# A change to a kernel

A Trainium2 kernel in raw Bass. Each change is traced through the code before it is run; then its result is given, and at the end why.

## The inputs

From the reference program:

~~~python
D_MODEL = 1024
BATCH = 1
SEQ = 128
DEPTH = 2
DEC_BATCH = 1
DEC_SEQ = 256
PAST_LEN = 128
GRID_W = 64
N_MIXERS = 2
N_A_LAYERS = (DEPTH + 1) // 2
N_B_LAYERS = DEPTH // 2
A_HEAD_DIM = 64
A_HEADS = D_MODEL // A_HEAD_DIM
A_KV_HEADS = 4
B_HEAD_DIM = 64
B_HEADS = D_MODEL // (2 * B_HEAD_DIM)
N_EXPERTS = 16
N_GROUPS = 4
EXPERTS_PER_GROUP = N_EXPERTS // N_GROUPS
TOP_K = 2
D_EXPERT = 512
N_MOD = 6
ROPE_THETA = 10000.0
Q_BLOCK = 128
EPS = 1e-6
kernel_name = 'hybrid_diffusion_gqa_diffattn_grouped_moe_step'
_drawn_inputs = setup_inputs
def setup_inputs(seed: int = 0) -> dict:
    key = jax.random.key(seed)
    ks = jax.random.split(key, 32)
    f32 = jnp.float32
    nrm = lambda k, shape, s: jax.random.normal(k, shape, f32) * s
    D = D_MODEL
    return {
        'x_prompt': nrm(ks[0], (BATCH, SEQ, D), 1.0),
        'x_sample': nrm(ks[1], (DEC_BATCH, DEC_SEQ, D), 1.0),
        'cache_k_a': nrm(ks[2], (DEC_BATCH, N_A_LAYERS, PAST_LEN, A_KV_HEADS, A_HEAD_DIM), 1.0),
        'cache_v_a': nrm(ks[3], (DEC_BATCH, N_A_LAYERS, PAST_LEN, A_KV_HEADS, A_HEAD_DIM), 1.0),
        'cache_k_b': nrm(ks[4], (DEC_BATCH, N_B_LAYERS, PAST_LEN, B_HEADS, 2, B_HEAD_DIM), 1.0),
        'cache_v_b': nrm(ks[5], (DEC_BATCH, N_B_LAYERS, PAST_LEN, B_HEADS, 2 * B_HEAD_DIM), 1.0),
        'c': nrm(ks[6], (DEC_BATCH, D), 1.0),
        'c_ctx': nrm(ks[7], (D,), 1.0),
        'w_mod': nrm(ks[8], (DEPTH, D, N_MOD * D), 0.5 * D ** -0.5),
        'b_mod': nrm(ks[9], (DEPTH, N_MOD * D), 0.02),
        'g_attn': 1.0 + nrm(ks[10], (DEPTH, D), 0.02),
        'g_ffn': 1.0 + nrm(ks[11], (DEPTH, D), 0.02),
        'w_qkv_a': nrm(ks[12], (N_A_LAYERS, D, (A_HEADS + 2 * A_KV_HEADS) * A_HEAD_DIM), D ** -0.5),
        'w_o_a': nrm(ks[13], (N_A_LAYERS, A_HEADS * A_HEAD_DIM, D), (A_HEADS * A_HEAD_DIM) ** -0.5),
        'g_q_a': 1.0 + nrm(ks[14], (N_A_LAYERS, A_HEAD_DIM), 0.02),
        'g_k_a': 1.0 + nrm(ks[15], (N_A_LAYERS, A_HEAD_DIM), 0.02),
        'w_qkv_b': nrm(ks[16], (N_B_LAYERS, D, 3 * D), D ** -0.5),
        'w_o_b': nrm(ks[17], (N_B_LAYERS, D, D), D ** -0.5),
        'lam_q1': nrm(ks[18], (N_B_LAYERS, B_HEAD_DIM), 0.1),
        'lam_k1': nrm(ks[19], (N_B_LAYERS, B_HEAD_DIM), 0.1),
        'lam_q2': nrm(ks[20], (N_B_LAYERS, B_HEAD_DIM), 0.1),
        'lam_k2': nrm(ks[21], (N_B_LAYERS, B_HEAD_DIM), 0.1),
        'g_sub_b': 1.0 + nrm(ks[22], (N_B_LAYERS, 2 * B_HEAD_DIM), 0.02),
        'w_router': nrm(ks[23], (D, N_EXPERTS), D ** -0.5),
        'b_router': nrm(ks[24], (N_EXPERTS,), 0.01),
        'w_gate': nrm(ks[25], (DEPTH, N_EXPERTS, D, D_EXPERT), D ** -0.5),
        'w_up': nrm(ks[26], (DEPTH, N_EXPERTS, D, D_EXPERT), D ** -0.5),
        'w_down': nrm(ks[27], (DEPTH, N_EXPERTS, D_EXPERT, D), D_EXPERT ** -0.5),
        'g_final': 1.0 + nrm(ks[28], (D,), 0.02),
    }
def setup_inputs(seed=0):
    import zlib
    import numpy as np
    out = dict(_drawn_inputs(seed))
    spreads = {}
    factors = {'g_attn': 2.943,
     'g_q_a': 8.0,
     'g_k_a': 3.014,
     'lam_q2': 2.893,
     'lam_k2': 2.685,
     'g_sub_b': 25.651,
     'g_final': 7.495,
     'cache_k_a': 8.0,
     'cache_v_a': 8.0,
     'cache_k_b': 8.0,
     'cache_v_b': 8.0}
    for name, (base, spread) in spreads.items():
        noise = np.random.default_rng([zlib.crc32(name.encode()), seed]).standard_normal(out[name].shape)
        drawn = base * np.exp(spread * noise) if base else spread * noise
        out[name] = __import__('jax').numpy.asarray(drawn.astype(out[name].dtype))
    for name, factor in factors.items():
        out[name] = (out[name] * factor).astype(out[name].dtype)
    return out
~~~

## The kernel

This version passes the check below. Parts that the changes do not touch are left out, as marked.

~~~python
from contextlib import ExitStack
import numpy as np
import concourse.bass as bass
from concourse import mybir
F32 = mybir.dt.float32
I32 = mybir.dt.int32
ALU = mybir.AluOpType
ACT = mybir.ActivationFunctionType
X = mybir.AxisListType.X
P = 128
D = 1024
NT = 3
KC = D // P
# ... lines 14 to 19 left out
TILES = E + XT
# ... lines 21 to 23 left out
NSLOT = 6
N_MOD = 6
C_ID, C_UP, C_ONE = 0, 128, 256
C_COS, C_SIN = 384, 512
C_HALF, C_REVE, C_REVG, C_THR = 640, 641, 657, 661
C_N = 666
# ... lines 30 to 53 left out
def hybrid_step_kernel(nc, t_):
    with ExitStack() as ctx:
        def sb(name, shape, dt=F32):
            return ctx.enter_context(nc.sbuf_tensor(name, shape, dt))
        sems = {}
        def S(name):
            if name not in sems:
                sems[name] = ctx.enter_context(nc.semaphore(name))
            return sems[name]
# ... lines 63 to 73 left out
        def at(name, l, n):
            if name.endswith("_more"):
                return tile_sem(name, l), n
            return S(name), n + (FIRST[name] if l == 1 else 0)
# ... lines 78 to 83 left out
        gate_bc = sb("gate_bc", [P, 2, D])
        cf = sb("cf", [P, C_N])
        ci = sb("ci", [P, 12 + 2 * TILES], I32)
        modsb = sb("modsb", [P, 12, P])
        cs = sb("cs", [P, KC, 32])
        cvec = sb("cvec", [P, 2, KC])
        gcol = sb("gcol", [P, 2, KC])
        colp = sb("colp", [P, 2, 2, KC])
        a1 = sb("a1", [P, 2, KC])
# ... lines 93 to 95 left out
        rope_qk = sb("rope_qk", [P, 2, 2, 2, 64])
        gsub = sb("gsub", [P, P])
        small = sb("small", [P, 16])
# ... lines 99 to 106 stand in the diff
        tick = sb("tick", [1, TILES])
        lst = sb("lst", [P, 2 * TILES], I32)
        gi = sb("gi", [P, 2 * TILES], I32)
        PS = ctx.enter_context(nc.psum_tensor("PS", [P, 8, 512], F32))
        ident = cf[:, C_ID:C_ID + P]
        upper = cf[:, C_UP:C_UP + P]
        ones = cf[:, C_ONE:C_ONE + P]
        W_R1, W_R2, W_R3, W_V, W_KT, W_P, W_SQ = 0, 3072, 6144, 9216, 13312, 17408, 18944
# ... lines 115 to 117 left out
        hT = r1.rearrange("p (k n) -> p k n", k=KC)
        qT = r1.rearrange("p (k n) -> p k n", k=KC)
        xn = r2.rearrange("p (t n) -> p t n", t=NT)
        q = xn
        k_ = r3.rearrange("p (t n) -> p t n", t=NT)
# ... lines 123 to 126 left out
        pr_ = work[:, W_P:W_P + 1536].rearrange("p (i m n) -> p i m n", i=2, m=2)
        gate_flat = gate_bc[:].rearrange("p a b -> p (a b)")
        ptt = gate_flat[:, 0:1536].rearrange("p (i m n) -> p i m n", i=2, m=2)
# ... lines 130 to 135 left out
        gbc = work[:, W_V:W_V + 1024]
        junk = [work[:, W_R2 + 1024 * t:W_R2 + 1024 * (t + 1)] for t in range(NT)]
        hTr = work[:, W_V + 1024:W_V + 3072].rearrange("p (i b n) -> p i b n", i=2, b=2)
        sbc = work[:, W_KT:W_KT + 4096].rearrange("p (v m n) -> p v m n", v=2, m=2)
# ... lines 140 to 143 left out
        sg = work[:, W_X + 2048:W_X + 2560].rearrange("p (b n) -> p b n", b=2)
        hE = work[:, W_X + 2560:W_X + 3072].rearrange("p (b n) -> p b n", b=2)
        hTt = work[:, W_X + 3072:W_X + 3584].rearrange("p (b c n) -> p b c n", b=2, c=2)
# ... lines 147 to 153 stand in the diff
            jobs, n = [], 0
            def add(kind, l, j):
                nonlocal n
                jobs.append((kind, l, j, n % NSLOT, n // NSLOT))
                n += 1
            for j in range(4):
                add("mod", 0, j)
            for j in range(3):
# ... lines 162 to 171 stand in the diff
        place = {}
        for kind, l, j, s, _u in jobs:
            place[(kind, l, j)] = (s, uses[s])
# ... lines 175 to 178 left out
        jobs_b = [("qkv", 1, j) for j in range(6)] + [("wo", 1, j) for j in range(2)]
        for n, (kind, l, j) in enumerate(jobs_b):
# ... lines 181 to 192 left out
        def _(sp):
            freed = [None] * NSLOT
            def load(kind, l, j):
# ... lines 196 to 200 left out
                sp.dma_start(ring[:, s, :].rearrange("p (k n) -> p k n", k=KC), chunk_src(src, j)).then_inc(w_ready[s], 16)
            def expert(l, e, par):
                for m, w in enumerate((t_["w_gate"], t_["w_up"], t_["w_down"])):
                    s = 3 * par + m
                    src = w[l, bass.ds(e, 1)]
# ... lines 206 to 210 left out
            def experts(l):
                for par in range(2):
                    for m, s, a in expert(l, par, par):
                        sp.wait_ge(*freed[s])
                        sp.dma_start(a["dst"], a["src"]).then_inc(w_ready[s], 16)
                with sp.Fori(1, E // 2) as i:
                    for par in range(2):
                        for m, s, a in expert(l, 2 * i + par, par):
                            sp.wait_ge(*at("gu_main" if m < 2 else "down_main", l, 2 * i + (par - 1)))
# ... lines 220 to 229 stand in the diff
        def _(pool):
            def bc(ap1d):
                return ap1d.partition_broadcast(P)
            pool.memset(cs[:], 0.0).then_inc(S("cs_zero"), 1)
            for l in range(2):
                pool.dma_start(mod_d[l], t_["b_mod"][l].partition_broadcast(2)).then_inc(S("mod_bias"), 32)
            pool.memset(work[:, W_R3:W_X], 0.0).then_inc(S("work_zero"), 1)
            for l in range(2):
                pool.dma_start(gcol[:, l, :], t_["g_attn"][l].rearrange("(p k) -> p k", k=KC)).then_inc(S("ld_par"), 16)
            pool.dma_start(gqk[:, 0, :], bc(t_["g_q_a"][0])).then_inc(S("ld_par"), 16)
            pool.dma_start(gqk[:, 1, :], bc(t_["g_k_a"][0])).then_inc(S("ld_par"), 16)
            pool.dma_start(gsub[:], bc(t_["g_sub_b"][0])).then_inc(S("ld_par"), 16)
            for i, n in enumerate(("lam_q1", "lam_k1", "lam_q2", "lam_k2")):
                pool.dma_start(lamv[:, i, :], bc(t_[n][0])).then_inc(S("ld_par"), 16)
            pool.dma_start(wr[:], t_["w_router"].rearrange("(p k) e -> p k e", k=KC)).then_inc(S("ld_par"), 16)
            pool.dma_start(br[:], bc(t_["b_router"])).then_inc(S("ld_par"), 16)
            pool.wait_ge(S("ld_const"), 32)
            for l in range(2):
                pool.dma_start(list_ds[l].rearrange("(p c) w -> p (c w)", p=CAP), ci[0:CAP, 12:]).then_inc(S("list_init"), 16)
            def mod_store(l, part):
                lo, hi = (0, 4) if part == 0 else (4, 12)
                pool.wait_ge(S("mod_bias"), 64)
                pool.wait_ge(*at("mod_sb", l, hi))
                for vec in range(2):
                    pool.dma_start(mod_d[l, vec].rearrange("(n g c) -> g n c", g=4, c=P)[:, lo:hi, :],
                                   modsb[vec:P:32, lo:hi, :], accum_op=ALU.add).then_inc(S("mod_stored"), 16)
            def mod_cols(l):
                pool.wait_ge(*at("mod_stored", l, 32 if l == 0 else 64))
                for vec in range(2):
                    pool.dma_start(colp[:, vec, :, :],
                                   mod_d[l, vec, 0:2 * D].rearrange("(m p k) -> p m k", m=2, k=KC)).then_inc(S("ld_cols"), 16)
            def row_bc(dst, l, vec, m, sem):
                pool.dma_start(dst, bc(mod_d[l, vec, m * D:(m + 1) * D])).then_inc(S(sem), 16)
# ... lines 263 to 269 left out
            def states(l):
                n = 256 if l == 0 else 1024
                pool.wait_ge(*at("qkv_copied", l, 9 if l == 0 else 18))
                pool.dma_start(t_[f"state_v{l}"], v[:, 0, 0:n]).then_inc(S("state_out"), 16)
                if l == 0:
                    pool.wait_ge(*at("qk_ready", 0, 1))
                pool.dma_start(t_[f"state_k{l}"], k_[:, 0, 0:n]).then_inc(S("state_out"), 16)
            def ffn_rows(l):
                pool.wait_ge(*at("o_done", l, 24))
                for vec in range(2):
                    row_bc(gate_bc[:, vec, :], l, vec, 2, "ld_gate_attn")
                pool.dma_start(gbc, bc(t_["g_ffn"][l])).then_inc(S("ld_rows"), 16)
                for vec in range(2):
# ... lines 283 to 289 stand in the diff
                pool.wait_ge(*at("rows_ready", l, 1))
                pool.wait_ge(S("list_init"), 32)
                for k in range(2 * NT):
                    pool.indirect_dma_start(list_ds[l], bass.IndirectOffsetOnAxis(ap=rti[:, k:k + 1], axis=0),
                                            ci[:, 2 * k:2 * k + 2], None).then_inc(S("listed"), 16)
# ... lines 295 to 331 left out
                    gathered(e - 2)
                gathered(E - 2)
# ... lines 334 to 339 stand in the diff
                pool.wait_ge(*at("tiles_done", l, 1))
                for_each_more(scatter, tile_sem("scattered_more", l))
                pool.wait_ge(*at("scattered", l, 16 * E))
                for t in range(NT):
                    pool.dma_start(yk[:, t::NT, :].rearrange("p k (h n) -> p k h n", h=2),
                                   y_ds[l].rearrange("(k t p h) n -> t p k h n", k=2, p=P, h=2)[t]).then_inc(S(f"ld_y{t}"), 16)
            mod_store(0, 0)
            mod_cols(0)
            cache(0)
# ... lines 349 to 358 stand in the diff
            cache(1)
            states(1)
            ffn_rows(1)
            moe_dmas(1)
            pool.dma_start(ubuf, bc(t_["g_final"])).then_inc(S("ld_gf"), 16)
            for t in range(NT):
                pool.wait_ge(S("y_ready"), t + 1)
                dst = t_["y_prompt"] if t == 0 else t_["y_sample"][P * (t - 1):P * t, :]
# ... lines 367 to 374 stand in the diff
            return slice(0, P) if t == 0 else slice(P, 4 * P)
        QK_BANK = (1, 3, 5, 6)
# ... lines 377 to 387 left out
        def _(pe):
# ... lines 389 to 393 left out
            def mod_slot(l, j):
                s = slot_ready("mod", l, j)
                if l == 0 and j == 0:
                    pe.wait_ge(S("cs_ready"), 1)
                if j or l:
                    pe.wait_ge(*at("mod_sb", l, j))
                for k in range(KC):
                    for g in range(4):
# ... lines 402 to 411 stand in the diff
            def project(l, kind, nslots, lhs, ready, then=None):
                for j in range(nslots):
                    s = slot_ready(kind, l, j)
                    for t in range(NT):
# ... lines 416 to 418 left out
                        else:
                            pe.wait_ge(*at(f"{kind}_copied", l, n - NT + 1))
                        for k in range(KC):
                            mm = pe.matmul(PS[:, 2 * t, :], lhs[:, k, P * t:P * (t + 1)], ring[:, s, 512 * k:512 * (k + 1)],
                                           start=(k == 0), stop=(k == KC - 1))
                        mm.then_inc(S(f"{kind}_done"), 1)
                        if then and j == nslots - 1 and t:
# ... lines 426 to 431 stand in the diff
            def qk_transposes(l):
                pe.wait_ge(*at("ld_cache", l, 32))
                for n, (what, b, a, cnt) in enumerate(qk_groups(l)):
# ... lines 435 to 442 left out
                    for c in range(cnt):
                        i = a + c
                        if what == "k":
                            src = kc[:, P * i:P * (i + 1)] if b == 3 else k_[:, b, P * i:P * (i + 1)]
                        else:
                            src = q[:, b, P * i:P * (i + 1)]
                        tr = pe.transpose(PS[:, QK_BANK[n % 4], P * c:P * (c + 1)], src, ident)
                    tr.then_inc(S("qk_turned"), 1)
            def scores(l, i):
                t, pr = steps[i]
                nk = P * len(blocks_of(t))
# ... lines 454 to 460 left out
                for m in range(2):
                    mm = pe.matmul(PS[:, 2 * (i % 2) + m, 0:nk], qT[64 * m:64 * m + 64, pr, P * t:P * (t + 1)],
                                   kT[64 * m:64 * m + 64, pr // 4 if l == 0 else pr, kcols(t)], start=True, stop=True)
                mm.then_inc(S("s_done"), 1)
# ... lines 465 to 477 stand in the diff
                bl = blocks_of(t)
                pe.wait_ge(*at("pT_act", l, i + 1))
                if l == 0:
                    pe.wait_ge(*at("pT_dve", l, i + 1))
                if i or l:
                    pe.wait_ge(*at("o_copied", l, i))
                for m in range(2 if l == 0 else 1):
                    for c, b in enumerate(bl):
                        if l == 0:
                            g = 2 * (pr // 4) + m
                            out, vals = PS[:, 6, 64 * m:64 * m + 64], v[:, b, 64 * g:64 * g + 64]
                        else:
                            out, vals = PS[:, 6, 0:P], v[:, b, P * pr:P * (pr + 1)]
                        mm = pe.matmul(out, ptt[:, i % 2, m, P * c:P * (c + 1)], vals, start=(c == 0), stop=(c == len(bl) - 1))
# ... lines 492 to 506 stand in the diff
                    pe.wait_ge(*(at("o_copied", 0, 8 * (t + 1)) if l == 0 else (S("o_ready"), t + 1)))
                    for c in range(4):
                        tr = pe.transpose(PS[:, g, P * c:P * (c + 1)], q[:, t, 4 * half + c::KC], ident)
                    tr.then_inc(S("o_turned"), 1)
# ... lines 511 to 515 left out
            def logits(l, t):
                pe.wait_ge(*at("h_ready", l, t + 1))
                B = (1, 3) if t % 2 == 0 else (5, 7)
# ... lines 519 to 521 left out
                for half in range(2):
# ... lines 523 to 525 left out
                    tr.then_inc(S("hr_turned"), 1)
# ... lines 527 to 541 left out
            def experts(l):
# ... lines 543 to 605 left out
                    expert(i, 0)
                    expert(i, 1)
# ... lines 608 to 631 stand in the diff
            chain = [0]
            def link(ins):
                chain[0] += 1
                ins.then_inc(S("dve_chain"), 1)
                dve.wait_ge(S("dve_chain"), chain[0])
            def done(ins, sem, n):
                sem = S(sem) if isinstance(sem, str) else sem
                ins.then_inc(sem, 1)
                dve.wait_ge(sem, n)
            roots = [0]
            def rstd(n, inv_n, o=0):
                roots[0] += 1
# ... lines 644 to 654 stand in the diff
                for vec in range(2):
# ... lines 656 to 670 stand in the diff
                    for t in range(2):
                        cos, sin = (cf[:, o + 64 * t:o + 64 * (t + 1)] for o in (C_COS, C_SIN))
# ... lines 673 to 676 left out
                        for f in range(2):
                            ins = dve.tensor_tensor(o4[:, :, f, :], s4[:, :, f, :], g4[:, :, 1 - f, :], ALU.mult)
# ... lines 679 to 719 left out
            def evac_group(l, n, what, b, a, cnt, copy):
                src = PS[:, QK_BANK[n % 4], 0:P * cnt].rearrange("p (c n) -> p c n", c=cnt)
                dst = (kT if what == "k" else qT)[:, a:a + cnt, P * b:P * (b + 1)]
# ... lines 723 to 728 left out
            def row_max(l, i):
                t, pr = steps[i]
                nk = P * len(blocks_of(t))
                dve.wait_ge(*at("s_done", l, i + 1))
                dve.tensor_reduce(nm[:, i % 2, :], PS[:, 2 * (i % 2):2 * (i % 2) + 2, 0:nk], X, ALU.max,
                                  negate=True).then_inc(S("nm_ready"), 1)
# ... lines 735 to 761 stand in the diff
            def sub_norm(t):
                dve.wait_ge(S("o_squared"), 8 * (t + 1))
                rstd(8, 1.0 / P, 8 * t)
                for h in range(8):
                    ins = dve.scalar_tensor_tensor(q[:, t, P * h:P * (h + 1)], q[:, t, P * h:P * (h + 1)],
                                                   rs[:, 8 * t + h:8 * t + h + 1], gsub[:], ALU.mult, ALU.mult)
# ... lines 768 to 780 stand in the diff
                dve.wait_ge(*at("state_out", l, 32))
                for g in range(0, 6, 2):
                    dve.wait_ge(*at("o_turned", l, g + 1))
                    dve.tensor_copy(oT[:, 0:4, P * (g // 2):P * (g // 2 + 1)],
# ... lines 785 to 794 stand in the diff
                        done(dve.tensor_tensor(tmp2[:, 0:512], PS[:, 2 * t, :], gate_bc[:, min(t, 1), 512 * j:512 * (j + 1)],
                                               ALU.mult), *at("wo_copied", l, n + 1))
# ... lines 797 to 800 left out
            def norm_ffn(l, t):
                dve.wait_ge(*at("sq_ffn", l, t + 1))
                rstd(1, 1.0 / D, t)
                vec = min(t, 1)
# ... lines 805 to 893 left out
            def experts(l):
# ... lines 895 to 934 left out
                take_x(0, 512)
                with dve.Fori(0, E - 2) as e:
# ... lines 937 to 955 stand in the diff
                link(dve.tensor_reduce(small[:, i:i + 1], lamv[:, 2 * i, :], X, ALU.add))
            dve.tensor_scalar(gsub[:], gsub[:], 1.0 - lam0, None, ALU.mult).then_inc(S("lam_dots"), 1)
# ... lines 958 to 963 left out
            attention(0)
            oT_even(0)
# ... lines 966 to 975 stand in the diff
            oT_even(1)
# ... lines 977 to 1002 stand in the diff
                act.wait_ge(S("a1_ready" if l == 0 else "a1_ready_b"), 1)
                for g in range(1, 6, 2):
                    t = g // 2
                    vec = min(t, 1)
                    act.wait_ge(*at("xn_turned", l, g + 1))
                    for c in range(4):
                        ins = act.activation(hT[:, 4 + c, P * t:P * (t + 1)], PS[:, g, P * c:P * (c + 1)], ACT.Identity,
                                             scale=a1[:, vec, 4 + c:5 + c], bias=colp[:, vec, 0, 4 + c:5 + c])
                    ins.then_inc(S("hT_act"), 1)
            def take_qkv(l, js):
                for j in js:
                    for t in range(NT):
                        act.wait_ge(*at("qkv_done", l, NT * j + t + 1))
                        src = PS[:, 2 * t, :]
# ... lines 1017 to 1028 left out
                        ins.then_inc(S("qkv_copied"), 1)
            def square_heads(name, src, nh, o, copied):
                act.wait_ge(S("qkv_copied"), copied)
                for t in range(NT):
                    n = nh * 64
                    act.activation(sqb[:, o + n * t:o + n * (t + 1)], src[:, t, 0:n], ACT.Square).then_inc(S(name), 1)
            def qk_odd(l):
                for n, (what, b, a, cnt) in enumerate(qk_groups(l)):
                    if n % 2 == 1:
                        act.wait_ge(*at("qk_turned", l, n + 1))
                        src = PS[:, QK_BANK[n % 4], 0:P * cnt].rearrange("p (c n) -> p c n", c=cnt)
                        act.copy((kT if what == "k" else qT)[:, a:a + cnt, P * b:P * (b + 1)], src).then_inc(S("qkT_act"), 1)
            def exps(l, i):
                t, pr = steps[i]
                nk = P * len(blocks_of(t))
# ... lines 1044 to 1053 stand in the diff
                nk = P * len(blocks_of(t))
                m = 1 if l == 0 else 0
# ... lines 1056 to 1062 stand in the diff
                if i >= 2:
                    act.wait_ge(S("o_squared"), i - 1)
                act.activation(sqo[:, i % 2, :], q[:, t, P * pr:P * (pr + 1)], ACT.Square,
                               accum_out=ss[:, 8 * t + pr:8 * t + pr + 1]).then_inc(S("o_squared"), 1)
# ... lines 1067 to 1085 stand in the diff
                act.wait_ge(*at("state_out", l, 32))
                for g in range(1, 6, 2):
                    act.wait_ge(*at("o_turned", l, g + 1))
                    act.copy(oT[:, 4:8, P * (g // 2):P * (g // 2 + 1)],
                             PS[:, g, :].rearrange("p (c n) -> p c n", c=4)).then_inc(S("oT_act"), 1)
            def route(l):
                for t in range(NT):
                    act.wait_ge(*at("x_attn", l, NT + t + 1))
                    act.activation(junk[t], x[:, t, :], ACT.Square, accum_out=ss[:, t:t + 1]).then_inc(S("sq_ffn"), 1)
# ... lines 1095 to 1098 left out
                    act.copy(hTr[:, t % 2, 1, :], PS[:, 3 if t % 2 == 0 else 7, :]).then_inc(S("hr_act"), 1)
                act.wait_ge(*at("lg_ready", l, 1))
                act.activation(R(48, 48), R(48, 48), ACT.Sigmoid).then_inc(S("sig_ready"), 1)
            def experts(l):
# ... lines 1103 to 1128 left out
                        take_y(0, (e - 1) * 512, e)
                expert(0, first=True)
                with act.Fori(1, E) as e:
# ... lines 1132 to 1159 stand in the diff
                    root(48)
# ... lines 1161 to 1180 stand in the diff
_OUTS = [("y_prompt", (128, 1024)), ("y_sample", (256, 1024)), ("state_k0", (128, 256)), ("state_v0", (128, 256)),
         ("state_k1", (128, 1024)), ("state_v1", (128, 1024))]
def kernel(**inputs):
# ... lines 1184 to 1187 left out
    cf, ci = shape_constants()
# ... lines 1189 to 1198 left out
~~~

## The check

Each version is built for the chip and then run in the instruction-level simulator with its race detector on. The run must end, and the outputs must be finite and agree with the reference within bounds. A version can fail by a data race, a semaphore race, a deadlock, NaN or inf, wrong values, a read of memory that it has not written, or a refusal by the build. The simulator fills memory that was never written with NaN and refuses most reads of bytes that still belong to an earlier tile. The race detector takes semaphore waits and drains, with what follows from them, as order. Queue order serves between TensorE's matmuls and transposes, except in the row-tile case below; on another engine it does not order a compute instruction's write after an earlier compute instruction's read, whatever the distance. It also counts as data races, when nothing orders them, two engines on one PSUM bank and 32-partition quadrant, reads included; two matmuls from different row tiles of one tiling mode into one bank and quadrant; and two Pool instructions in which different Q7 cores both read or both write the same 16 partitions, the cores being counted from each operand's start partition. A wait on an engine's compute instruction covers its earlier compute instructions. Most reads of SBUF or PSUM bytes last written under another tensor's name are refused, padding included.

## Change 1, to the kernel above

~~~diff
--- before.py
+++ after.py
@@ -99,8 +99,8 @@
         ss = sb("ss", [P, 64])
         rs = sb("rs", [P, 64])
         nm = sb("nm", [P, 2, 2])
-        sm = sb("sm", [P, 2, 2])
-        rsm = sb("rsm", [P, 2, 2])
+        sm = sb("sm", [P, 4, 2])
+        rsm = sb("rsm", [P, 4, 2])
         work = sb("work", [P, 19456])
         rti = sb("rti", [P, 6], I32)
         nxi = sb("nxi", [P, E + 1], I32)
@@ -147,7 +147,7 @@
         yk = work[:, 0:6144].rearrange("p (j n) -> p j n", j=6)
         ubuf = work[:, 6144:7168]
         assert W_X + 3584 <= 19456
-        rt = modsb[:].rearrange("p a b -> p (a b)")
+        rt = work[:, W_V + 3072:W_V + 4096]
         def R(a, n):
             return rt[:, a:a + n]
         def plan():
@@ -162,10 +162,12 @@
                 add("qkv", 0, j)
             for j in range(4, 12):
                 add("mod", 0, j)
-            for j in range(12):
+            for j in range(6):
                 add("mod", 1, j)
             for j in range(2):
                 add("wo", 0, j)
+            for j in range(6, 12):
+                add("mod", 1, j)
             return jobs, n
         jobs, _ = plan()
         uses = [0] * NSLOT
@@ -220,10 +222,20 @@
                             sp.dma_start(a["dst"], a["src"]).then_inc(w_ready[s], 16)
                 for s in range(NSLOT):
                     freed[s] = at("gu_main" if s % 3 < 2 else "down_main", l, E - 1 + s // 3)
-            for kind, l, j, _s, _u in jobs:
+            sp.dma_start(cvec[:, 0, :], t_["c_ctx"].rearrange("(p k) -> p k", k=KC)).then_inc(S("ld_c"), 16)
+            sp.dma_start(cvec[:, 1, :], t_["c"][0].rearrange("(p k) -> p k", k=KC)).then_inc(S("ld_c"), 16)
+            sp.dma_start(x[:, 0, :], t_["x_prompt"][0]).then_inc(S("ld_x"), 16)
+            sp.dma_start(x[:, 1:3, :], t_["x_sample"][0].rearrange("(t p) n -> p t n", p=P)).then_inc(S("ld_x"), 16)
+            sp.dma_start(cf[:], t_["consts"]).then_inc(S("ld_const"), 16)
+            sp.dma_start(ci[:], t_["iconsts"]).then_inc(S("ld_const"), 16)
+            for n, (kind, l, j, _s, _u) in enumerate(jobs):
+                if n == NSLOT:
+                    sp.wait_ge(S("ld_cols"), 32)
                 load(kind, l, j)
             experts(0)
-            for kind, l, j in jobs_b:
+            for n, (kind, l, j) in enumerate(jobs_b):
+                if n == 2:
+                    sp.wait_ge(S("ld_y2"), 16)
                 load(kind, l, j)
             experts(1)
         @block.gpsimd
@@ -283,7 +295,6 @@
                     row_bc(sbc[:, vec, 0, :], l, vec, 3, "ld_rows")
                     row_bc(sbc[:, vec, 1, :], l, vec, 4, "ld_rows")
             def moe_dmas(l):
-                pool.wait_ge(*at("mod_stored", 1, 64))
                 for t in range(NT):
                     pool.wait_ge(*at("h_ready", l, t + 1))
                     pool.dma_start(h_ds[l].rearrange("(t p h) n -> t p (h n)", t=NT, h=2)[t], hperm[:, t, :]).then_inc(S("h_stored"), 16)
@@ -334,6 +345,11 @@
                 gathered(E - 1)
                 for vec in range(2):
                     row_bc(gate_bc[:, vec, :], l, vec, 5, "ld_gate_ffn")
+                if l == 0:
+                    mod_store(1, 1)
+                    pool.wait_ge(*at("hT_act", 0, 3))
+                    pool.wait_ge(*at("hT_dve", 0, 3))
+                    mod_cols(1)
                 for e in range(E):
                     pool.wait_ge(*at("y_main", l, e + 2))
                     scatter(e, S("scattered"))
@@ -349,10 +365,7 @@
             mod_store(0, 1)
             states(0)
             mod_store(1, 0)
-            mod_store(1, 1)
-            pool.wait_ge(*at("hT_act", 0, 3))
-            pool.wait_ge(*at("hT_dve", 0, 3))
-            mod_cols(1)
+            pool.wait_ge(*at("mod_stored", 0, 64))
             ffn_rows(0)
             moe_dmas(0)
             pool.wait_ge(*at("x_moe", 0, 3))
@@ -367,8 +380,13 @@
                 pool.dma_start(dst, yk[:, t, :]).then_inc(S("y_out"), 16)
             pool.wait_ge(S("y_out"), 16 * NT)
         steps = [(t, pr) for t in range(NT) for pr in range(8)]
-        MOD1_AT = (2, 5, 8, 10, 12, 14, 16, 18, 20, 22, 24, 25)
-        SUB_AT = (11, 19, 25)
+        MOD_BEFORE = [(0, 4), (0, 5), (0, 6)]
+        MOD_WITHIN = {i: slot for i, slot in zip((0, 2, 4, 6, 8, 10, 12, 14, 16, 19, 22),
+                                                 [(0, j) for j in range(7, 12)] + [(1, j) for j in range(6)])}
+        MOD_AFTER = [(1, j) for j in range(6, 12)]
+        SUB_AT = (11, 19, 26)
+        def pT_bank(l, i, m):
+            return 4 + m if l == 0 else 4 + i % 2
         def blocks_of(t):
             return [0] if t == 0 else [1, 2, 3]
         def kcols(t):
@@ -402,10 +420,10 @@
                         mm = pe.matmul(PS[32 * g:32 * g + 32, 7, 0:P], cs[:, k, :],
                                        ring[:, s, 512 * k + P * g:512 * k + P * (g + 1)], start=(k == 0), stop=(k == KC - 1))
                 mm.then_inc(S("mod_ps"), 1)
-            def norm_transposes(l):
-                for g in range(6):
-                    t, half = g // 2, g % 2
-                    pe.wait_ge(*at("xn_ready", l, t + 1))
+            def norm_transposes(l, t):
+                pe.wait_ge(*at("xn_ready", l, t + 1))
+                for half in range(2):
+                    g = 2 * t + half
                     for c in range(4):
                         tr = pe.transpose(PS[:, g, P * c:P * (c + 1)], xn[:, t, 4 * half + c::KC], ident)
                     tr.then_inc(S("xn_turned"), 1)
@@ -426,6 +444,9 @@
                             then(t - 1)
             def hT_ready(l):
                 def f(t):
+                    if l == 1:
+                        for u in ((0, 1), (2,), ())[t]:
+                            norm_transposes(1, u)
                     pe.wait_ge(*at("hT_dve", l, t + 1))
                     pe.wait_ge(*at("hT_act", l, t + 1))
                 return f
@@ -465,13 +486,14 @@
             def turn_p(l, i):
                 t, pr = steps[i]
                 pe.wait_ge(*(at("p_ready", 0, i + 1) if l == 0 else (S("a_ready"), i + 1)))
-                if i or l:
+                if l == 0 and i:
                     pe.wait_ge(*at("pT_act", l, i))
-                if i and l == 0:
                     pe.wait_ge(*at("pT_dve", l, i))
+                elif l:
+                    pe.wait_ge(*at("pT_act", l, max(i - 1, 0)))
                 for m in range(2 if l == 0 else 1):
                     for c in range(len(blocks_of(t))):
-                        tr = pe.transpose(PS[:, 4 + m, P * c:P * (c + 1)], pr_[:, i % 2, m, P * c:P * (c + 1)], ident)
+                        tr = pe.transpose(PS[:, pT_bank(l, i, m), P * c:P * (c + 1)], pr_[:, i % 2, m, P * c:P * (c + 1)], ident)
                 tr.then_inc(S("p_turned"), 1)
             def times_v(l, i):
                 t, pr = steps[i]
@@ -492,15 +514,15 @@
                 mm.then_inc(S("o_done"), 1)
             def attention(l):
                 n = len(steps)
-                for i in range(n + 2):
+                for i in range(n + 3):
+                    if 2 <= i < n + 2:
+                        turn_p(l, i - 2)
                     if i < n:
                         scores(l, i)
-                    if l == 0 and i in MOD1_AT:
-                        mod_slot(1, MOD1_AT.index(i))
-                    if 1 <= i <= n:
-                        turn_p(l, i - 1)
-                    if i >= 2:
-                        times_v(l, i - 2)
+                    if l == 0 and i in MOD_WITHIN:
+                        mod_slot(*MOD_WITHIN[i])
+                    if i >= 3:
+                        times_v(l, i - 3)
             def o_transposes(l):
                 for g in range(6):
                     t, half = g // 2, g % 2
@@ -608,24 +630,28 @@
                 expert(E // 2 - 1, 0)
                 expert(E // 2 - 1, 1, last=True)
                 down(0, E // 2 - 1, 1, E)
-            pe.wait_ge(S("ld_const"), 32)
             for l in range(2):
                 if l == 0:
                     mod_slot(0, 0)
-                norm_transposes(l)
-                if l == 0:
-                    for j in range(1, 4):
-                        mod_slot(0, j)
+                    mod_slot(0, 1)
+                    pe.wait_ge(S("ld_const"), 32)
+                    for t in range(NT):
+                        norm_transposes(0, t)
+                    mod_slot(0, 2)
+                    mod_slot(0, 3)
                 project(l, "qkv", 3 if l == 0 else 6, hT, hT_ready(l))
                 if l == 0:
-                    for j in range(4, 12):
-                        mod_slot(0, j)
+                    for slot in MOD_BEFORE:
+                        mod_slot(*slot)
                 qk_transposes(l)
                 attention(l)
                 o_transposes(l)
                 project(l, "wo", 2, oT, oT_ready(l), lambda t, l=l: logits(l, t))
                 logits(l, 2)
                 ranks(l)
+                if l == 0:
+                    for slot in MOD_AFTER:
+                        mod_slot(*slot)
                 experts(l)
         @block.vector
         def _(dve):
@@ -644,11 +670,10 @@
                 dve.tensor_scalar(rs[:, o:o + n], ss[:, o:o + n], inv_n, EPS, ALU.mult, ALU.add).then_inc(S("var_ready"), 1)
                 dve.wait_ge(S("std_ready"), roots[0])
                 link(dve.reciprocal(rs[:, o:o + n], rs[:, o:o + n]))
-            def norm_attn(l):
-                dve.wait_ge(*at("sq_attn", l, NT))
-                rstd(NT, 1.0 / D)
-                for t in range(NT):
-                    dve.tensor_scalar(xn[:, t, :], x[:, t, :], rs[:, t:t + 1], None, ALU.mult).then_inc(S("xn_ready"), 1)
+            def norm_attn(l, t):
+                dve.wait_ge(*at("sq_attn", l, t + 1))
+                rstd(1, 1.0 / D, t)
+                dve.tensor_scalar(xn[:, t, :], x[:, t, :], rs[:, t:t + 1], None, ALU.mult).then_inc(S("xn_ready"), 1)
             def cols(l):
                 dve.wait_ge(*at("ld_cols", l, 32))
                 dve.wait_ge(S("ld_par"), 16 * 11)
@@ -656,15 +681,13 @@
                     ins = dve.scalar_tensor_tensor(a1[:, vec, :], colp[:, vec, 1, :], 1.0, gcol[:, l, :], ALU.add, ALU.mult)
                 ins.then_inc(S("a1_ready" if l == 0 else "a1_ready_b"), 1)
                 dve.wait_ge(S("a1_ready" if l == 0 else "a1_ready_b"), 1)
-            def hT_even(l):
-                for g in range(0, 6, 2):
-                    t = g // 2
-                    vec = min(t, 1)
-                    dve.wait_ge(*at("xn_turned", l, g + 1))
-                    for c in range(4):
-                        ins = dve.tensor_scalar(hT[:, c, P * t:P * (t + 1)], PS[:, g, P * c:P * (c + 1)],
-                                                a1[:, vec, c:c + 1], colp[:, vec, 0, c:c + 1], ALU.mult, ALU.add)
-                    ins.then_inc(S("hT_dve"), 1)
+            def hT_even(l, t):
+                vec = min(t, 1)
+                dve.wait_ge(*at("xn_turned", l, 2 * t + 1))
+                for c in range(4):
+                    ins = dve.tensor_scalar(hT[:, c, P * t:P * (t + 1)], PS[:, 2 * t, P * c:P * (c + 1)],
+                                            a1[:, vec, c:c + 1], colp[:, vec, 0, c:c + 1], ALU.mult, ALU.add)
+                ins.then_inc(S("hT_dve"), 1)
             def rope_tables():
                 link(dve.tensor_scalar(gqk[:, 0, :], gqk[:, 0, :], 0.125, None, ALU.mult))
                 for w in range(2):
@@ -735,27 +758,33 @@
             def after_exp(l, i):
                 t, pr = steps[i]
                 nk = P * len(blocks_of(t))
+                r = rsm[:, i % 4, :]
                 dve.wait_ge(*at("p_ready", l, i + 1))
-                if l == 0 and i >= 2:
-                    dve.wait_ge(S("o_copied"), i - 1)
-                link(dve.reciprocal(rsm[:, i % 2, :], sm[:, i % 2, :]))
                 if l == 0:
-                    dve.wait_ge(*at("p_turned", l, i + 1))
-                    if i >= 2:
-                        dve.wait_ge(*at("o_done", l, i - 1))
-                    dve.tensor_copy(ptt[:, i % 2, 0, 0:nk], PS[:, 4, 0:nk]).then_inc(S("pT_dve"), 1)
-                else:
-                    dve.tensor_tensor(rsm[:, i % 2, 1:2], rsm[:, i % 2, 1:2], small[:, 4:5], ALU.mult)
-                    link(dve.tensor_scalar(pr_[:, i % 2, 0, 0:nk], pr_[:, i % 2, 0, 0:nk], rsm[:, i % 2, 0:1], None, ALU.mult))
-                    dve.scalar_tensor_tensor(pr_[:, i % 2, 0, 0:nk], pr_[:, i % 2, 1, 0:nk], rsm[:, i % 2, 1:2],
-                                             pr_[:, i % 2, 0, 0:nk], ALU.mult, ALU.add).then_inc(S("a_ready"), 1)
+                    if i >= 4:
+                        dve.wait_ge(S("o_copied"), i - 3)
+                    dve.reciprocal(r, sm[:, i % 4, :]).then_inc(S("rsm_ready"), 1)
+                    return
+                link(dve.reciprocal(r, sm[:, i % 4, :]))
+                dve.tensor_tensor(r[:, 1:2], r[:, 1:2], small[:, 4:5], ALU.mult)
+                link(dve.tensor_scalar(pr_[:, i % 2, 0, 0:nk], pr_[:, i % 2, 0, 0:nk], r[:, 0:1], None, ALU.mult))
+                dve.scalar_tensor_tensor(pr_[:, i % 2, 0, 0:nk], pr_[:, i % 2, 1, 0:nk], r[:, 1:2],
+                                         pr_[:, i % 2, 0, 0:nk], ALU.mult, ALU.add).then_inc(S("a_ready"), 1)
+            def take_pT(i):
+                t, pr = steps[i]
+                nk = P * len(blocks_of(t))
+                dve.wait_ge(*at("p_turned", 0, i + 1))
+                if i >= 2:
+                    dve.wait_ge(*at("o_done", 0, i - 1))
+                dve.tensor_copy(ptt[:, i % 2, 0, 0:nk], PS[:, 4, 0:nk]).then_inc(S("pT_dve"), 1)
             def take_o(l, i):
                 t, pr = steps[i]
                 dve.wait_ge(*at("o_done", l, i + 1))
                 if l == 0:
                     dst = q[:, t, :].rearrange("p (m f d) -> p m f d", m=2, f=2)[:, pr // 4, :, 64 * (pr % 4):64 * (pr % 4) + 64]
                     src = PS[:, 6, 0:P].rearrange("p (f d) -> p f d", f=2)
-                    dve.tensor_tensor(dst, src, rsm[:, i % 2, :].unsqueeze(2).to_broadcast([P, 2, 64]),
+                    dve.wait_ge(S("rsm_ready"), i + 1)
+                    dve.tensor_tensor(dst, src, rsm[:, i % 4, :].unsqueeze(2).to_broadcast([P, 2, 64]),
                                       ALU.mult).then_inc(S("o_copied"), 1)
                 else:
                     dve.tensor_copy(q[:, t, P * pr:P * (pr + 1)], PS[:, 6, 0:P]).then_inc(S("o_copied"), 1)
@@ -768,13 +797,15 @@
                 done(ins, "o_ready", t + 1)
             def attention(l):
                 n = len(steps)
-                for i in range(n + 2):
+                for i in range(n + 3):
+                    if l == 0 and 2 <= i < n + 2:
+                        take_pT(i - 2)
                     if i < n:
                         row_max(l, i)
                     if 1 <= i <= n:
                         after_exp(l, i - 1)
-                    if i >= 2:
-                        take_o(l, i - 2)
+                    if i >= 3:
+                        take_o(l, i - 3)
                     if l == 1 and i in SUB_AT:
                         sub_norm(SUB_AT.index(i))
             def oT_even(l):
@@ -785,10 +816,12 @@
                                     PS[:, g, :].rearrange("p (c n) -> p c n", c=4)).then_inc(S("oT_dve"), 1)
             def attn_to_ffn(l):
                 dve.wait_ge(*at("ld_gate_attn", l, 32))
-                dve.wait_ge(*at("ld_rows", l, 80))
-                for vec in range(2):
-                    link(dve.scalar_tensor_tensor(sbc[:, vec, 1, :], sbc[:, vec, 1, :], 1.0, gbc, ALU.add, ALU.mult))
                 for j in range(2):
+                    if j == 1:
+                        dve.wait_ge(*at("ld_rows", l, 80))
+                        for vec in range(2):
+                            ins = dve.scalar_tensor_tensor(sbc[:, vec, 1, :], sbc[:, vec, 1, :], 1.0, gbc, ALU.add, ALU.mult)
+                        link(ins)
                     for t in range(NT):
                         n = NT * j + t
                         dve.wait_ge(*at("wo_done", l, n + 1))
@@ -937,19 +970,23 @@
                     expert(e)
                 expert(E - 2, 1)
                 expert(E - 1, 0)
-            def combine(l):
-                dve.wait_ge(*at("ld_gate_ffn", l, 32))
-                for t in range(NT):
-                    dve.wait_ge(*at("y_scaled", l, t + 1))
-                    link(dve.scalar_tensor_tensor(yk[:, t, :], yk[:, NT + t, :], small[:, 11 + t:12 + t], yk[:, t, :], ALU.mult, ALU.add))
-                    link(dve.tensor_tensor(yk[:, t, :], yk[:, t, :], gate_bc[:, min(t, 1), :], ALU.mult))
-                    done(dve.tensor_tensor(x[:, t, :], x[:, t, :], yk[:, t, :], ALU.add), *at("x_moe", l, t + 1))
+            def combine(l, t):
+                dve.wait_ge(*at("y_scaled", l, t + 1))
+                link(dve.scalar_tensor_tensor(yk[:, t, :], yk[:, NT + t, :], small[:, 11 + t:12 + t], yk[:, t, :], ALU.mult, ALU.add))
+                link(dve.tensor_tensor(yk[:, t, :], yk[:, t, :], gate_bc[:, min(t, 1), :], ALU.mult))
+                done(dve.tensor_tensor(x[:, t, :], x[:, t, :], yk[:, t, :], ALU.add), *at("x_moe", l, t + 1))
+            def last_norm(t):
+                dve.wait_ge(S("sq_final"), t + 1)
+                rstd(1, 1.0 / D, t)
+                dve.scalar_tensor_tensor(yk[:, t, :], x[:, t, :], rs[:, t:t + 1], ubuf, ALU.mult, ALU.mult).then_inc(S("y_ready"), 1)
             dve.memset(small[:], 0.0).then_inc(S("small_zero"), 1)
             dve.wait_ge(S("small_zero"), 1)
             dve.wait_ge(S("ld_x"), 32)
-            norm_attn(0)
+            for t in range(NT):
+                norm_attn(0, t)
             cols(0)
-            hT_even(0)
+            for t in range(NT):
+                hT_even(0, t)
             lam0 = 0.8 - 0.6 * float(np.exp(-0.3))
             for i in range(2):
                 link(dve.tensor_tensor(lamv[:, 2 * i, :], lamv[:, 2 * i, :], lamv[:, 2 * i + 1, :], ALU.mult))
@@ -966,10 +1003,15 @@
             attn_to_ffn(0)
             route(0)
             experts(0)
-            combine(0)
-            norm_attn(1)
             cols(1)
-            hT_even(1)
+            dve.wait_ge(*at("ld_gate_ffn", 0, 32))
+            for t in range(NT + 2):
+                if t < NT:
+                    combine(0, t)
+                if 1 <= t <= NT:
+                    norm_attn(1, t - 1)
+                if t >= 2:
+                    hT_even(1, t - 2)
             qk_norm_rope(1)
             qk_even(1)
             attention(1)
@@ -977,26 +1019,29 @@
             attn_to_ffn(1)
             route(1)
             experts(1)
-            combine(1)
-            dve.wait_ge(S("sq_final"), NT)
-            rstd(NT, 1.0 / D)
+            dve.wait_ge(*at("ld_gate_ffn", 1, 32))
             dve.wait_ge(S("ld_gf"), 16)
-            for t in range(NT):
-                dve.scalar_tensor_tensor(yk[:, t, :], x[:, t, :], rs[:, t:t + 1], ubuf, ALU.mult, ALU.mult).then_inc(S("y_ready"), 1)
+            for t in range(NT + 1):
+                if t < NT:
+                    combine(1, t)
+                if t >= 1:
+                    last_norm(t - 1)
         @block.scalar
         def _(act):
-            def squares(tag, dst, before):
-                for t in range(NT):
-                    act.wait_ge(*before(t))
-                    act.activation(dst(t), x[:, t, :], ACT.Square, accum_out=ss[:, t:t + 1]).then_inc(S(f"sq_{tag}"), 1)
+            def square(tag, dst, t):
+                act.activation(dst, x[:, t, :], ACT.Square, accum_out=ss[:, t:t + 1]).then_inc(S(f"sq_{tag}"), 1)
+                root(1, t)
+            def scale_y(l, t):
+                act.wait_ge(*at(f"ld_y{t}", l, 16))
+                act.activation(yk[:, t, :], yk[:, t, :], ACT.Identity, scale=small[:, 8 + t:9 + t]).then_inc(S("y_scaled"), 1)
             roots = [0]
             def root(n, o=0):
                 roots[0] += 1
                 act.wait_ge(S("var_ready"), roots[0])
                 act.activation(rs[:, o:o + n], rs[:, o:o + n], ACT.Sqrt).then_inc(S("std_ready"), 1)
             def take_mod(l, j):
-                if l == 1 and j == 0:
-                    act.wait_ge(S("mod_stored"), 64)
+                if l == 1 and j in (0, 3):
+                    act.wait_ge(S("mod_stored"), 32 if j == 0 else 64)
                 act.wait_ge(*at("mod_ps", l, j + 1))
                 act.copy(modsb[:, j, :], PS[:, 7, 0:P]).then_inc(S("mod_sb"), 1)
             def hT_odd(l):
@@ -1044,10 +1089,11 @@
                 act.wait_ge(*at("nm_ready", l, i + 1))
                 if i >= 2:
                     act.wait_ge(*at("p_turned", l, i - 1))
-                    act.wait_ge(*(at("pT_dve", 0, i - 1) if l == 0 else (S("a_ready"), i - 1)))
+                if i >= 4 and l == 0:
+                    act.wait_ge(S("rsm_ready"), i - 3)
                 for m in range(2):
                     ins = act.activation(pr_[:, i % 2, m, 0:nk], PS[:, 2 * (i % 2) + m, 0:nk], ACT.Exp,
-                                         bias=nm[:, i % 2, m:m + 1], accum_out=sm[:, i % 2, m:m + 1])
+                                         bias=nm[:, i % 2, m:m + 1], accum_out=sm[:, i % 4, m:m + 1])
                 ins.then_inc(S("p_ready"), 1)
             def take_pT(l, i):
                 t, pr = steps[i]
@@ -1056,7 +1102,7 @@
                 act.wait_ge(*at("p_turned", l, i + 1))
                 if i >= 2:
                     act.wait_ge(*at("o_done", l, i - 1))
-                act.copy(ptt[:, i % 2, m, 0:nk], PS[:, 4 + m, 0:nk]).then_inc(S("pT_act"), 1)
+                act.copy(ptt[:, i % 2, m, 0:nk], PS[:, pT_bank(l, i, m), 0:nk]).then_inc(S("pT_act"), 1)
             def square_o(i):
                 t, pr = steps[i]
                 act.wait_ge(*at("o_copied", 1, i + 1))
@@ -1067,19 +1113,19 @@
             def attention(l):
                 n = len(steps)
                 squared = 0
-                for i in range(n + 2):
+                for i in range(n + 3):
+                    if 2 <= i < n + 2:
+                        take_pT(l, i - 2)
                     if i < n:
                         exps(l, i)
-                    if l == 0 and i in MOD1_AT:
-                        take_mod(1, MOD1_AT.index(i))
-                    if 1 <= i <= n:
-                        take_pT(l, i - 1)
+                    if l == 0 and i in MOD_WITHIN:
+                        take_mod(*MOD_WITHIN[i])
                     if l == 1 and i in SUB_AT:
                         while squared < 8 * (SUB_AT.index(i) + 1):
                             square_o(squared)
                             squared += 1
                         root(8, 8 * SUB_AT.index(i))
-                    elif l == 1 and i >= 3 and squared < i - 2:
+                    elif l == 1 and i >= 4 and squared < i - 3:
                         square_o(squared)
                         squared += 1
             def oT_odd(l):
@@ -1132,28 +1178,19 @@
                     expert(e)
                 take_y(0, (E - 1) * 512, E)
                 act.copy(ss[0:1, 22:23], cf[0:1, 0:1]).then_inc(S("tiles_done"), 1)
-            act.dma_start(cvec[:, 0, :], t_["c_ctx"].rearrange("(p k) -> p k", k=KC)).then_inc(S("ld_c"), 16)
-            act.dma_start(cvec[:, 1, :], t_["c"][0].rearrange("(p k) -> p k", k=KC)).then_inc(S("ld_c"), 16)
-            act.dma_start(x[:, 0, :], t_["x_prompt"][0]).then_inc(S("ld_x"), 16)
-            act.dma_start(x[:, 1:3, :], t_["x_sample"][0].rearrange("(t p) n -> p t n", p=P)).then_inc(S("ld_x"), 16)
-            act.dma_start(cf[:], t_["consts"]).then_inc(S("ld_const"), 16)
-            act.dma_start(ci[:], t_["iconsts"]).then_inc(S("ld_const"), 16)
             act.wait_ge(S("ld_c"), 32)
             act.wait_ge(S("cs_zero"), 1)
             act.activation(cs[:, :, 0:2], cvec[:].rearrange("p v k -> p k v"), ACT.Silu).then_inc(S("cs_ready"), 1)
             act.wait_ge(S("work_zero"), 1)
-            squares("attn", lambda t: k_[:, t, :], lambda t: (S("ld_x"), 32))
-            root(NT)
+            act.wait_ge(S("ld_x"), 32)
+            for t in range(NT):
+                square("attn", k_[:, t, :], t)
             for j in range(4):
                 take_mod(0, j)
             hT_odd(0)
             act.wait_ge(S("lam_dots"), 1)
             act.activation(small[:, 2:4], small[:, 0:2], ACT.Exp).then_inc(S("lam_exp"), 1)
             for l in range(2):
-                if l == 1:
-                    squares("attn", lambda t: k_[:, t, :], lambda t: at("x_moe", 0, NT))
-                    root(NT)
-                    hT_odd(1)
                 if l == 0:
                     take_qkv(0, (0, 1))
                     square_heads("q_squared", q, 16, 0, 6)
@@ -1161,20 +1198,27 @@
                     take_qkv(0, (2,))
                     square_heads("k_squared", k_, 4, 3072, 9)
                     root(12)
-                    for j in range(4, 12):
-                        take_mod(0, j)
+                    for slot in MOD_BEFORE:
+                        take_mod(*slot)
                 else:
                     take_qkv(1, range(6))
                 qk_odd(l)
                 attention(l)
                 oT_odd(l)
                 route(l)
+                if l == 0:
+                    for slot in MOD_AFTER:
+                        take_mod(*slot)
                 experts(l)
-                for t in range(NT):
-                    act.wait_ge(*at(f"ld_y{t}", l, 16))
-                    act.activation(yk[:, t, :], yk[:, t, :], ACT.Identity, scale=small[:, 8 + t:9 + t]).then_inc(S("y_scaled"), 1)
-            squares("final", lambda t: yk[:, 3 + t, :], lambda t: at("x_moe", 1, t + 1))
-            root(NT)
+                for t in range(NT + 1):
+                    if t < NT:
+                        scale_y(l, t)
+                    if t >= 1:
+                        act.wait_ge(*at("x_moe", l, t))
+                        square("attn" if l == 0 else "final", k_[:, t - 1, :] if l == 0 else yk[:, 2 + t, :], t - 1)
+                if l == 0:
+                    act.wait_ge(*at("x_moe", 0, NT))
+                    hT_odd(1)
 _INS = ['x_prompt', 'x_sample', 'cache_k_a', 'cache_v_a', 'cache_k_b', 'cache_v_b', 'c', 'c_ctx', 'w_mod', 'b_mod',
         'g_attn', 'g_ffn', 'w_qkv_a', 'w_o_a', 'g_q_a', 'g_k_a', 'w_qkv_b', 'w_o_b', 'lam_q1', 'lam_k1', 'lam_q2',
         'lam_k2', 'g_sub_b', 'w_router', 'b_router', 'w_gate', 'w_up', 'w_down', 'g_final']
~~~

### Trace

1. Hunks in order.
- `sm`, `rsm`: two to four slots.
- `rt`: from `modsb` to `work[12288:13312]`.
- `plan`: `("mod",1,6..11)` after `wo`.
- SP takes the constant, `cvec` and `x` loads; waits on `ld_cols` 32 and `ld_y2` 16.
- Pool: `mod_store(1,1)`, `mod_cols(1)` move into `moe_dmas(0)`; a wait `mod_stored` 64 is added, one on `(1,64)` removed.
- `MOD_*`, `SUB_AT`, `pT_bank`.
- PE: per-tile `norm_transposes`, new `turn_p` waits, attention one trip deeper, mod slots spread out (bank 7).
- DVE: per-tile norms, `rsm_ready`, `take_pT`, sbc scaling at `j == 1`, interleaved combine, norm and `hT_even`.
- ACT: matching orders and waits.

2. Does the ring order match the PE? The jobs are mod0 0-3, qkv 0-2, mod0 4-11, mod1 0-5, wo 0-1, mod1 6-11: 29, as before. The PE consumes mod0 0-3, qkv, mod0 4-6, then `MOD_WITHIN` (mod0 7-11 at trips 0,2,4,6,8; mod1 0-5 at 10,12,14,16,19,22), wo, mod1 6-11. ACT's `take_mod` calls follow the same order. It matches.

3. Can SP's new waits hang? At `n == 6`, `ld_cols` 32 needs `mod_cols(0)`, hence `mod_sb` 4, hence jobs 0-3, already issued; Pool's earlier `ld_const` loads are issued before them. `ld_y2` 16 needs experts(0) and its scatters, none of which needs `jobs_b`. No cycle.

4. Start-up order. PE now waits `ld_const` after two mod slots. They read `cs` and `ring`, not `ident`, and the wait stands before the first transpose. ACT waits `ld_c` and `ld_x` itself. `square` includes a root per tile; DVE's `norm_attn(0,t)` raises `var_ready` t+1 after `sq_attn` t+1. The pairs line up 1,2,3.

5. `modsb` reuse. `take_mod(1,0)` waits `mod_stored` 32: columns 0-3 of layer 0 are stored. `j == 3` waits 64, before column 4 is rewritten. Could increments of a later store meet 64? `mod_store(1,0)` needs `mod_sb` 16, raised after ACT's wait for 64, so only layer 0's stores can. Pool's own 64 wait comes after that and is already true. `mod_cols(1)` awaits the layer-1 total and both `hT` counts before overwriting `colp`; DVE's `ld_cols` wait carries that order to `a1`.

6. The moved `rt`. Block 3 of `v` occupies 12288..13312, if `v` is the 4096 columns from W_V in four blocks; `times_v` reads it last. DVE's `take_o` waits `o_done` to 24 before any routing write. `gbc` ends at 10240, `hTr` spans 10240..12288, `sbc` starts at 13312: disjoint. The initial memset starts at W_R3. The largest `R` index and W_X stand in left-out lines.

7. Attention, layer 0. Trip 0: scores(0), row_max(0), exps(0). Trip 2: `turn_p(0)` waits `p_ready` 1; DVE and ACT copy bank 4 and bank 5. Trip 3: `turn_p(1)` waits `pT_act` 1 and `pT_dve` 1; `times_v(0)`, `take_o(0)`. Trip 12: `take_pT(10)` waits `o_done` 9, given by `times_v(8)` in PE trip 11. Trip 26: `times_v(23)`, `take_o(23)`. No wait points forward.

8. Is the four-slot reuse guarded? `exps(4)` writes `sm[:,0]` after `rsm_ready` 1, the reciprocal of step 0. `after_exp(4)` writes `rsm[:,0]` after `o_copied` 1, the read of step 0. `take_o(i)` waits `rsm_ready` i+1, so DVE's read after its own write has a semaphore. Step 23 uses slot 3 by the same counts. Closed.

9. The removed `a_ready` wait in layer-1 `exps`. DVE reads both halves of `pr_`. `exps(i)` still waits `p_turned` i-1, and the PE turned step i-2 only after `a_ready` i-1. The order follows through the PE, for `sm` too.

10. Layer-1 banks 4 and 5. `turn_p(i)` waits `pT_act` i-1, the copy of step i-2 in that bank. At i=0 and 1 the older readers are the q/k evacuations; `a_ready` 1 comes from DVE after `qk_even` and after ACT's `p_ready`, so both are covered. `SUB_AT` 11, 19, 26: squares need `o_copied` 8, 16, 24, from `take_o(7)` trip 10, `take_o(15)` trip 18, `take_o(23)` trip 26 before `sub_norm`.

11. The interleaved tail overlaps `yk` (0..6144) with `hT` (0..3072) and `xn` (3072..6144). `norm_attn(1,0)` writes `yk[:,3]`, already read by `combine(0,0)`. `hT_even(1,0)` reaches column 1280, in `yk[:,0]` and `yk[:,1]`; it runs in trip 2, after `combine(0,2)`, each combine being linked. ACT's `hT_odd(1)` waits `x_moe` 3. Closed.

12. PE side of that tail: `f(0)` transposes tiles 0 and 1, needing `xn_ready` 2 of layer 1. DVE does `norm_attn(1,1)` in trip 2 before `hT_even(1,0)`, so no cycle. `f(1)` needs tile 2, normed in trip 3 before `hT_even(1,1)`. ACT trip 1 runs `scale_y(1)` before its square; DVE's `combine(0,1)` needs just that.

13. Final norm. ACT squares into `yk[:, 2 + t]`, that is 3+(t-1), read by `combine(1,t-1)` before `x_moe`. `last_norm` writes `yk[:,t]` after its combine. `ld_gf` depends on Pool only, after `moe_dmas(1)`.

14. `attn_to_ffn`: `sbc` scaling links only the second operation; a wait on it covers the first, and `norm_ffn` uses it after `j == 1`.

15. Bank 7 around `MOD_AFTER`. `mod_slot(1,6)` writes bank 7 after `ranks`. ACT's last visible read, the `hTr` copy for t=1, precedes the later logits work. Which bank `ranks` writes, and what the first `experts` write to bank 7 waits for after `take_mod(1,11)` reads it, are in left-out lines. The Trainium skill's PSUM page says that two engines on one bank and quadrant at once raise an error, so this is the place where a race could sit; no printed line shows one.

16. Weighing. The slot counts, rings, `modsb` stores and `yk` overlaps all close. The riskiest printed access is `hT_even(1,t-2)` writing over `yk`, closed by the linked `combine` calls ahead of it in trip 2. A residual risk is bank 7 at the expert start, or `rt` against an unseen buffer. The forecast is a pass.

Verdict before the run: it passes the check (chance of passing: 70 in 100).

### Result

The version passed the check.

## Why change 1 passed

A near version failed with a semaphore race:

~~~text
SemaphoreRace: Pool (I-267) waits for semaphore $122 mod_stored >= 64, which can be met by Pool (I-256) (incremented it to 48), Pool (I-257) (incremented it to 64) and also by Pool (I-264) (incremented it to 80), Pool (I-265) (incremented it to 96): on hardware the wait may pass after either.
~~~

From that version to this one:

~~~diff
--- before.py
+++ after.py
@@ -1041,5 +1041,5 @@
                 act.activation(rs[:, o:o + n], rs[:, o:o + n], ACT.Sqrt).then_inc(S("std_ready"), 1)
             def take_mod(l, j):
-                if l == 1 and j in (0, 4):
+                if l == 1 and j in (0, 3):
                     act.wait_ge(S("mod_stored"), 32 if j == 0 else 64)
                 act.wait_ge(*at("mod_ps", l, j + 1))
~~~

The easiest break is `mod_stored` in layer 0's batch. Pool issues `mod_store(0, 1)` (increments to 48 and 64), then `mod_store(1, 0)` (to 80 and 96), and only then `pool.wait_ge(*at("mod_stored", 0, 64))`. If the later DMAs start while the earlier ones are in flight, a count of 64 may come from either pair.

`mod_store(1, 0)` waits for `mod_sb` 12 + 4 = 16, which `take_mod(1, 3)` raises. The line `if l == 1 and j in (0, 3):` makes ACT wait for 64 before that copy, so both layer-0 stores have landed before `mod_sb` reaches 16. Only they can meet 64.

With `(0, 4)`, ACT waited one slot too late: `mod_sb` reached 16 with no wait for 64. Column 4 of `modsb` still had ACT's wait for 64 before its overwrite, but the count was not protected. The message names this: I-267's wait for 64 can be met by I-256 and I-257, and also by I-264 and I-265.

The deciding rule is the one behind the message: a wait must not be reachable by an increment that it did not count and that is ordered neither after the wait nor after the increments that it counted. The Trainium skill's DMA page gives the hardware ground: DMAs in flight together on one semaphore can fill each other's count.

The trace in hindsight. The forecast was right. Step 5 decided it: it asks whether later stores could meet 64 and closes that through `mod_sb` 16.

Step 3 is false at "Pool's earlier `ld_const` loads": SP issues those loads, and Pool only waits for them. Step 10 is false at "the older readers are the q/k evacuations": `QK_BANK = (1, 3, 5, 6)` has no bank 4. That bank's last earlier layer-1 reader is ACT's `take_qkv`, from `PS[:, 2 * t, :]` at t = 2, ordered by ACT's later `p_ready`.

Steps 6 and 15 rested partly on left-out lines. The result settles, in the simulator only, the doubts over bank 7 and `rt`. Step 16 names the `yk` overlap as riskiest and leaves out the counter.

To carry over. When DMA stores that share a counter are moved or interleaved, check that each batch's full count that some wait asks for is awaited before whatever releases the next batch, not merely before the source buffer's next overwrite.
